# A change to a kernel

A Trainium2 kernel in Tile. Each change is traced through the code before it is run; then its result is given, and at the end why.

## The inputs

From the reference program:

~~~python
D_MODEL = 2048
BATCH = 1
SEQ = 256
DEPTH = 2
CHUNK = 64
Q_BLOCK = 128
CONV_DIM = D_MODEL
CONV_WIDTH = 31
N_HEADS = 16
QK_NOPE = 128
QK_ROPE = 64
QK_HEAD = QK_NOPE + QK_ROPE
V_HEAD = 128
MLA_DIM = N_HEADS * V_HEAD
Q_LORA = 512
KV_LORA = 512
ROPE_THETA = 10000.0
EPS = 1e-6
IN_SIZES = (CONV_DIM, CONV_DIM, CONV_DIM, Q_LORA, KV_LORA, QK_ROPE, MLA_DIM, D_MODEL, D_MODEL)
IN_DIM = 3 * CONV_DIM + Q_LORA + KV_LORA + QK_ROPE + MLA_DIM + 2 * D_MODEL
kernel_name = "hybrid_conformer_mla_gated_merge"
_drawn_inputs = setup_inputs
def setup_inputs(seed: int = 0) -> dict:
    key = jax.random.key(seed)
    ks = jax.random.split(key, 24)
    f32 = jnp.float32
    def nrm(k, shape, scale):
        return jax.random.normal(k, shape, f32) * scale
    def gain(k, shape):
        return 1.0 + 0.02 * jax.random.normal(k, shape, f32)
    x = jax.random.normal(ks[0], (BATCH, SEQ, D_MODEL), f32)
    offsets = jax.random.randint(ks[1], (BATCH, 1), 0, 1024, dtype=jnp.int32)
    positions = offsets + jnp.arange(SEQ, dtype=jnp.int32)[None, :]
    return {
        "x": x,
        "positions": positions,
        "norm_g": gain(ks[2], (DEPTH, D_MODEL)),
        "w_in": nrm(ks[3], (DEPTH, D_MODEL, IN_DIM), D_MODEL ** -0.5),
        "conv_w": nrm(ks[4], (DEPTH, CONV_WIDTH, CONV_DIM), CONV_WIDTH ** -0.5),
        "conv_b": nrm(ks[5], (DEPTH, CONV_DIM), 0.02),
        "conv_ln_g": gain(ks[6], (DEPTH, CONV_DIM)),
        "conv_ln_b": nrm(ks[7], (DEPTH, CONV_DIM), 0.02),
        "q_a_g": gain(ks[8], (DEPTH, Q_LORA)),
        "w_uq": nrm(ks[9], (DEPTH, Q_LORA, N_HEADS * QK_HEAD), Q_LORA ** -0.5),
        "kv_a_g": gain(ks[10], (DEPTH, KV_LORA)),
        "w_ukv": nrm(ks[11], (DEPTH, KV_LORA, N_HEADS * (QK_NOPE + V_HEAD)), KV_LORA ** -0.5),
        "q_norm_g": gain(ks[12], (DEPTH, QK_HEAD)),
        "k_norm_g": gain(ks[13], (DEPTH, QK_HEAD)),
        "w_proj_conv": nrm(ks[14], (DEPTH, CONV_DIM, D_MODEL), CONV_DIM ** -0.5),
        "w_proj_mla": nrm(ks[15], (DEPTH, MLA_DIM, D_MODEL), MLA_DIM ** -0.5),
        "w_out": nrm(ks[16], (DEPTH, D_MODEL, D_MODEL), D_MODEL ** -0.5),
    }
def setup_inputs(seed=0):
    import zlib
    import numpy as np
    out = dict(_drawn_inputs(seed))
    spreads = {}
    factors = {'norm_g': 6.338,
     'conv_b': 4.653,
     'conv_ln_g': 8.0,
     'conv_ln_b': 8.0,
     'q_a_g': 8.0,
     'kv_a_g': 8.0,
     'q_norm_g': 8.0,
     'k_norm_g': 8.0}
    for name, (base, spread) in spreads.items():
        noise = np.random.default_rng([zlib.crc32(name.encode()), seed]).standard_normal(out[name].shape)
        drawn = base * np.exp(spread * noise) if base else spread * noise
        out[name] = __import__('jax').numpy.asarray(drawn.astype(out[name].dtype))
    for name, factor in factors.items():
        out[name] = (out[name] * factor).astype(out[name].dtype)
    return out
~~~

## The kernel

This version passes the check below. Parts that the changes do not touch are left out, as marked.

~~~python
from collections import deque
from contextlib import ExitStack
import numpy as np
import concourse.bass as bass
import concourse.tile as tile
from concourse import mybir
from concourse._compat import with_exitstack
from concourse.masks import make_identity
F32 = mybir.dt.float32
F32R = mybir.dt.float32r
I32 = mybir.dt.int32
AF = mybir.ActivationFunctionType
ALU = mybir.AluOpType
AX = mybir.AxisListType
PSUM = bass.MemoryType.PSUM
P = 128
T = 2
SEQ = 256
D = 2048
NCT = D // P
DEPTH = 2
CONV_W = 31
PAD = CONV_W - 1
N_HEADS = 16
NOPE = 128
ROPE = 64
HALF = ROPE // 2
QK = NOPE + ROPE
# ... lines 29 to 36 stand in the diff
O_A, O_GLU, O_CGATE = 0, D, 2 * D
O_DOWN = 3 * D
O_MGATE = O_DOWN + DOWN
# ... lines 40 to 50 stand in the diff
    pi = Fraction(
        "3.14159265358979323846264338327950288419716939937510582097494459230781640628620899"
    )
    rest, out = 1 / (2 * pi), []
    for i in range(REVOLUTION_PIECES):
        unit = Fraction(1, 1 << (12 * (i + 1)))
        n = int(rest / unit)
        out.append(float(n * unit))
        rest -= n * unit
    return out
def blocks_of_layer():
    s = {"win": [], "wuq": [], "wukv": [], "wpc": [], "wpm": [], "wo": []}
    for _, n in DOWN_BLOCKS:
        s["win"].append(n)
    s["win"] += [512] * 24
    s["wuq"] = [2 * QK] * NPAIR
    s["wukv"] = [2 * (NOPE + VH)] * NPAIR
    for w in ("wpc", "wpm", "wo"):
# ... lines 69 to 75 stand in the diff
    layer_c = pool("layer_c", 1)
    raw_p = pool("raw", 3)
    split_p = pool("split", 3)
    big = pool("big", 6)
    uv_p = pool("uv", 9)
    work = pool("work", 1)
    work2 = pool("work2", 2)
    wide_p = pool("wide", 4)
    small = pool("small", 2)
    dram = pool("dram", 1, space=bass.MemoryType.DRAM)
    acc_p = pool("acc", 4, space=PSUM)
    tp_p = pool("tp", 2, space=PSUM)
    s_p = pool("s", 1, space=PSUM)
    x1_dram = dram.tile([T, P, D], F32, name="x1_dram")
    streams = {"win": (win, 16), "wuq": (wuq, 4), "wukv": (wukv, 4), "wpc": (wpc, 16), "wpm": (wpm, 16), "wo": (wo, 16)}
    taken = {}
    pieces, splits = [], []
    def plan(layer, stream):
        ap, nk = streams[stream]
        i, at = taken.get((layer, stream), (0, 0))
        n = blocks_of_layer()[stream][i]
        mine = []
        for g in range(nk // KG):
            size = P * KG * n
            pieces.append((ap[layer, at : at + size].rearrange("(p k c) -> p k c", p=P, k=KG), n))
            at += size
            for h in range(KG // KS):
                splits.append((len(pieces) - 1, h, n))
                mine.append(len(splits) - 1)
        taken[layer, stream] = (i + 1, at)
# ... lines 106 to 118 stand in the diff
            return
        piece, h, n = splits[i]
        load(piece)
        r = loaded[piece][:, h * KS : (h + 1) * KS, :]
        hi = split_p.tile([P, KS, n], F32R, tag="hi", name=f"hi{i}")
        lo = split_p.tile([P, KS, n], F32R, tag="lo", name=f"lo{i}")
        with tc.high_priority(offset=SPLIT_SOONER):
            nc.scalar.copy(hi, r)
            nc.vector.tensor_sub(lo, r, hi.bitcast(F32))
        done[i] = hi, lo
        for a in range(1, LOAD_AHEAD + 1):
            load(piece + a)
    attn, fill = deque(), deque()
    budget = {"fill": 0.0, "rate": 0.0}
    def background():
        if attn:
            attn.popleft()()
        budget["fill"] = min(budget["fill"] + budget["rate"], 4.0)
# ... lines 137 to 146 stand in the diff
            (f[1] if isinstance(f, tuple) else f)()
    def product(planned, stat, evacuate):
        nk, n, mine = planned
        pts = [acc_p.tile([P, 512], F32, tag="acc", name=f"acc{mine[0]}_{t}") for t in range(T)]
        for j, i in enumerate(mine):
            for a in range(SPLIT_AHEAD + 1):
                split(i + a)
            hi, lo = done[i]
            for t in range(T):
                for kk in range(KS):
                    k = j * KS + kk
                    sh, sl = stat(k, t)
                    first, last = k == 0, k == nk - 1
                    nc.tensor.matmul(pts[t][:, :n], sh, hi[:, kk, :], start=first, stop=False)
                    nc.tensor.matmul(pts[t][:, :n], sh, lo[:, kk, :], start=False, stop=False)
                    nc.tensor.matmul(pts[t][:, :n], sl, hi[:, kk, :], start=False, stop=last)
# ... lines 163 to 167 left out
    def stat_of(hi, lo):
        return lambda k, t: (hi[:, k, t * P : (t + 1) * P], lo[:, k, t * P : (t + 1) * P])
    def rsqrt(y, ms):
        shape = list(ms.shape)
        t = (wide_p if shape[-1] > 8 else work).tile(shape, F32, tag="w" if shape[-1] > 8 else f"rsq{shape[-1]}", name="rsq_t")
        yi, ti = y.bitcast(I32), t.bitcast(I32)
        nc.vector.tensor_scalar(ti, ms.bitcast(I32), 1, None, op0=ALU.logical_shift_right)
        nc.vector.tensor_scalar(yi, ti, -1.0, RSQRT_SEED, op0=ALU.mult, op1=ALU.add)
        for _ in range(3):
            nc.vector.tensor_mul(t, y, y)
            nc.vector.scalar_tensor_tensor(t, t, -0.5, ms, op0=ALU.mult, op1=ALU.mult)
            nc.vector.scalar_tensor_tensor(y, t, 1.5, y, op0=ALU.add, op1=ALU.mult)
    def rms_factor(out_ap, sums, n):
        ms = small.tile(list(sums.shape), F32, tag=f"ms{sums.shape[-1]}", name="ms")
        nc.vector.tensor_scalar(ms, sums, 1.0 / n, EPS, op0=ALU.mult, op1=ALU.add)
        rsqrt(out_ap, ms)
    ident = const.tile([P, P], F32, name="ident")
# ... lines 185 to 198 stand in the diff
        n = T * HALF
        invf_t = const.tile([P, HALF], F32, name="invf_t")
        nc.gpsimd.dma_start(invf_t, invf.partition_broadcast(P))
        pos_t = const.tile([P, T], I32, name="pos_t")
        nc.gpsimd.dma_start(pos_t, pos)
        posf = const.tile([P, T], F32, name="posf")
        nc.vector.tensor_copy(posf, pos_t)
        ang = const.tile([P, T, HALF], F32, name="ang")
        for t in range(T):
            nc.vector.tensor_scalar(ang[:, t, :], invf_t, posf[:, t : t + 1], None, op0=ALU.mult)
        ah = const.tile([P, T, HALF], F32R, name="ang_hi")
        nc.vector.tensor_copy(ah, ang)
        al = const.tile([P, T, HALF], F32, name="ang_lo")
        nc.vector.tensor_sub(al, ang, ah.bitcast(F32))
        turn = const.tile([P, T, HALF], F32, name="turn")
        whole = const.tile([P, T, HALF], F32, name="whole")
        frac = const.tile([P, T, HALF], F32, name="frac")
        big_half = 1.5 * 2.0**23
        def reduce_to(dst, src, scale):
            nc.vector.tensor_scalar(whole, src, scale, big_half, op0=ALU.mult, op1=ALU.add)
            nc.vector.tensor_scalar(whole, whole, -big_half, None, op0=ALU.add)
            nc.vector.scalar_tensor_tensor(dst, src, scale, whole, op0=ALU.mult, op1=ALU.subtract)
        first = True
        for piece in revolution_pieces():
            for a in (ah.bitcast(F32), al):
                reduce_to(turn if first else frac, a, piece)
                if not first:
                    nc.vector.tensor_add(turn, turn, frac)
                first = False
        for dst, shift in ((sin2, 0.0), (cos2, 0.25)):
            nc.vector.tensor_scalar(frac, turn, shift, None, op0=ALU.add)
            reduce_to(ang, frac, 1.0)
            for h in range(2):
                nc.scalar.activation(dst[:, :, h, :], ang, AF.Sin, scale=2.0 * np.pi)
    rinv_x = const.tile([P, T], F32, name="rinv_x")
    ss_x = const.tile([P, T, 4], F32, name="ss_x")
    def sum_x():
        tot = small.tile([P, T], F32, tag="totx", name="totx")
        nc.vector.reduce_sum(tot, ss_x, axis=AX.X)
# ... lines 238 to 247 stand in the diff
        )
    def first_sums():
# ... lines 250 to 256 stand in the diff
    for l in range(DEPTH):
        last_layer = l == DEPTH - 1
        C = consts[l]
        col = lambda base, i=0, C=C: C[:, base + i : base + i + 1]
        order = [("down", i, "win") for i in range(len(DOWN_BLOCKS))] + [("glu", 0, "win")]
        for b in range(NPAIR):
            order += [("uq", b, "wuq"), ("ukv", b, "wukv")]
            if b + 1 < 8:
                order.append(("glu", b + 1, "win"))
        for kind, s in (("mgate", "win"), ("gmla", "win"), ("pmla", "wpm"), ("gconv", "win"), ("cgate", "win"), ("pconv", "wpc"), ("wout", "wo")):
            order += [(kind, i, s) for i in range(4)]
        planned = [(k, i, plan(l, s)) for k, i, s in order]
# ... lines 269 to 282 stand in the diff
        def down_after(down=down, qkc=qkc, ss_d=ss_d, r_d=r_d, kpe=kpe, ccq=ccq, ssq_t=ssq_t, gqk=gqk, row=row, C=C):
            for t in range(T):
                for i, (a, n) in enumerate(((0, LORA), (LORA, LORA), (2 * LORA, ROPE))):
                    junk = work.tile([P, 512], F32, tag="junk", name="junk")
                    nc.scalar.activation(junk[:, :n], down[:, t, a : a + n], AF.Square, accum_out=ss_d[:, i, t : t + 1])
            rms_factor(r_d.rearrange("p a t -> p (a t)"), ss_d[:, 0:2, :].rearrange("p a t -> p (a t)"), LORA)
            for i in range(2):
                for t in range(T):
                    d = down[:, t, i * LORA : (i + 1) * LORA]
                    nc.vector.scalar_tensor_tensor(
                        d, d, r_d[:, i, t : t + 1], row[:, i * LORA : (i + 1) * LORA], op0=ALU.mult, op1=ALU.mult
                    )
            for c in range(0, 8, 2):
                tp = tp_p.tile([P, 2, SEQ], F32, tag="tp", name="tp_d")
                for j in range(2):
                    for t in range(T):
                        nc.tensor.transpose(
                            tp[:, j, t * P : (t + 1) * P], down[:, t, (c + j) * P : (c + j + 1) * P], ident
                        )
                nc.scalar.copy(qkc[:, 0, c : c + 2, :], tp)
                nc.vector.tensor_sub(qkc[:, 1, c : c + 2, :], tp, qkc[:, 0, c : c + 2, :].bitcast(F32))
            def gained(dst, table, base):
                g = row[:, base : base + ROPE].unsqueeze(1).broadcast_to([P, T, ROPE])
                nc.vector.tensor_mul(dst, table.rearrange("p t h d -> p t (h d)"), g)
            gained(ccq, cos2, R_KR)
            gained(ssq_t, sin2, R_KR)
            ka = work.tile([P, T, ROPE], F32, tag="qa", name="ka")
            kb = work.tile([P, T, ROPE], F32, tag="qb", name="kb")
            kp = down[:, :, 2 * LORA :]
            nc.vector.tensor_mul(ka, kp, ccq)
            nc.vector.tensor_mul(kb, kp, ssq_t)
            nc.vector.tensor_sub(kpe[:, :, :HALF], ka[:, :, :HALF], kb[:, :, HALF:])
# ... lines 315 to 329 stand in the diff
            [pv[:, 1536 + i * 512 : 2048 + i * 512].rearrange("p (t h d) -> p t h d", t=T, h=2) for i in (2 * j, 2 * j + 1)]
            for j in range(2)
        ]
        o_sb = big.tile([P, N_HEADS, SEQ], F32, tag="big", name=f"o_sb{l}")
        rinv = layer_c.tile([P, T, N_HEADS], F32, tag="rinv", name="rinv")
        pairs = {}
        def pair_of(b, pairs=pairs, v_split=v_split):
# ... lines 337 to 343 stand in the diff
                )
            return pairs[b]
        def uq_evac(b, t, ps, pair_of=pair_of):
            p = pair_of(b)
            nc.scalar.copy(p["q"][:, t].rearrange("p h d -> p (h d)"), ps)
            for h in range(2):
                junk = work.tile([P, 512], F32, tag="junk", name="junk")
                nc.scalar.activation(
                    junk[:, :QK], ps[:, h * QK : (h + 1) * QK], AF.Square, accum_out=p["ss"][:, 0, t, h : h + 1]
                )
        def ukv_evac(b, t, ps, pair_of=pair_of):
            p = pair_of(b)
# ... lines 356 to 366 stand in the diff
                ss, q, k = p["ss"], p["q"], p["k"]
                nc.vector.tensor_add(ss[:, 1], ss[:, 1], ss_d[:, 2, :].unsqueeze(2).broadcast_to([P, T, 2]))
                r = small.tile([P, 2, T, 2], F32, tag="r_p", name="r_p")
                flat = lambda a: a.rearrange("p a t h -> p (a t h)")
                rms_factor(flat(r), flat(ss), QK)
                rs = small.tile([P, T, 2], F32, tag="rs_p", name="rs_p")
# ... lines 373 to 422 stand in the diff
                nc.vector.tensor_mul(nb, nb, st["rs"])
                pr = work.tile([P, 2 * P + 2 * SEQ], F32, tag="pr", name="pr")
                sums = small.tile([P, T, 2], F32, tag="sums", name="sums")
                at = 0
                st["pr"] = []
                for t, s, nkeys in ((0, s0, P), (1, s1, SEQ)):
                    for h in range(2):
                        dst = pr[:, at : at + nkeys]
                        nc.scalar.activation(
                            dst, s[:, h, :], AF.Exp,
                            bias=nb[:, t, h : h + 1], scale=st["rs"][:, t, h : h + 1],
                            accum_out=sums[:, t, h : h + 1],
                        )
                        st["pr"].append(dst)
                        at += nkeys
                nc.vector.reciprocal(rinv[:, :, 2 * b : 2 * b + 2], sums)
            def turn_p():
                pr = st["pr"]
                tp0 = tp_p.tile([P, 2, SEQ], F32, tag="tp", name="tp_p0")
                tp1 = tp_p.tile([P, 2, P], F32, tag="tp", name="tp_p1")
                for h in range(2):
                    nc.tensor.transpose(tp0[:, h, :P], pr[h], ident)
                for h in range(2):
                    nc.tensor.transpose(tp0[:, h, P:], pr[2 + h][:, :P], ident)
                for h in range(2):
                    nc.tensor.transpose(tp1[:, h, :], pr[2 + h][:, P:], ident)
                for dst, src in ((slice(0, SEQ), tp0), (slice(SEQ, SEQ + P), tp1)):
                    nc.scalar.copy(pt_h[:, :, dst], src)
                    nc.vector.tensor_sub(pt_l[:, :, dst], src, pt_h[:, :, dst].bitcast(F32))
            def values():
                o_ps = tp_p.tile([P, 2, SEQ], F32, tag="tp", name="o_ps")
                pt, v = (pt_h, pt_l), (p["vh"], p["vl"])
                for h in range(2):
                    todo = [(0, 0, 0), (1, 0, 0), (1, 1, 0), (1, 0, 1), (0, 1, 0), (0, 0, 1)]
                    for n, (kt, i, j) in enumerate(todo):
                        queries = slice(0, SEQ) if kt == 0 else slice(SEQ, SEQ + P)
                        nc.tensor.matmul(
                            o_ps[:, h, kt * P :], v[j][:, kt, h, :], pt[i][:, h, queries],
                            start=n == 0, stop=n == len(todo) - 1,
                        )
# ... lines 463 to 471 stand in the diff
        glu_tp = {}
        def glu_evac(b, t, ps, us=us, glu_tp=glu_tp):
            r = rinv_x[:, t : t + 1]
            su = wide_p.tile([P, 2, 256], F32, tag="w", name="su")
            sg, u = su[:, 0], su[:, 1]
            nc.scalar.activation(sg, ps[:, 256:], AF.Sigmoid, scale=r)
            nc.vector.scalar_tensor_tensor(u, ps[:, :256], r, sg, op0=ALU.mult, op1=ALU.mult)
            if t == 0:
                glu_tp[b] = tp_p.tile([P, 2, SEQ], F32, tag="tp", name="tp_u")
            for j in range(2):
                nc.tensor.transpose(glu_tp[b][:, j, t * P : (t + 1) * P], u[:, j * P : (j + 1) * P], ident)
            if t == T - 1:
                ut = uv_p.tile([P, 2, PAD + SEQ], F32, tag="uv", name="u_t")
                nc.gpsimd.memset(ut[:, :, :PAD], 0.0)
                nc.scalar.copy(ut[:, :, PAD:], glu_tp.pop(b))
                us[b] = ut
        def conv(b, us=us, vs=vs, s1=s1, C=C):
            def tap(k):
                if k == 0:
                    vs[b] = uv_p.tile([P, 2, PAD + SEQ], F32, tag="uv", name="v_t")
                u, v = us[b], vs[b]
                for j in range(2):
                    ct = 2 * b + j
# ... lines 495 to 505 stand in the diff
                            nc.vector.tensor_copy(s1, v[:, j, :SEQ])
                        else:
                            nc.vector.tensor_add(s1, s1, v[:, j, :SEQ])
                    us.pop(b)
# ... lines 510 to 517 stand in the diff
                mu = tp_p.tile([P, SEQ], F32, tag="tp", name="mu")
                nc.tensor.matmul(mu, ones, s1, start=True, stop=True)
                nc.vector.tensor_copy(mu_sb, mu)
            def centre(b):
                v = vs[b][:, :, :SEQ]
                nc.vector.tensor_sub(v, v, wide(mu_sb))
                if b == 0:
                    nc.scalar.activation(s2, v, AF.Square)
                else:
                    sq = wide_p.tile([P, 2, SEQ], F32, tag="w", name="sq")
                    nc.scalar.activation(sq, v, AF.Square)
                    nc.vector.tensor_add(s2, s2, sq)
            def var():
                ps = tp_p.tile([P, SEQ], F32, tag="tp", name="var")
                for j in range(2):
                    nc.tensor.matmul(ps, ones, s2[:, j, :], start=j == 0, stop=j == 1)
                nc.vector.tensor_scalar(ms, ps, EPS, None, op0=ALU.add)
                rsqrt(rstd, ms)
            def apply(b):
                v = vs[b][:, :, :SEQ]
                nc.vector.tensor_mul(v, v, wide(rstd))
                for j in range(2):
                    ct = 2 * b + j
                    nc.scalar.activation(
                        v[:, j, :], v[:, j, :], AF.Silu,
                        bias=C[:, C_LB + ct : C_LB + ct + 1], scale=C[:, C_LG + ct : C_LG + ct + 1],
                    )
            fill.append((0.8, mean))
            for b in range(8):
                fill.append((1.2, lambda b=b: centre(b)))
            fill.append((4.5, var))
            for b in range(8):
                fill.append((0.7, lambda b=b: apply(b)))
        keep = {}
        def four(evac_src, dst_hi, dst_lo, c, t):
            tp = tp_p.tile([P, 4, P], F32, tag="tp", name="tp4")
            for j in range(4):
                nc.tensor.transpose(tp[:, j, :], evac_src[:, j * P : (j + 1) * P], ident)
            sl = (slice(None), slice(4 * c, 4 * c + 4), slice(t * P, (t + 1) * P))
            nc.scalar.copy(dst_hi[sl], tp)
            nc.vector.tensor_sub(dst_lo[sl], tp, dst_hi[sl].bitcast(F32))
        def mgate_evac(c, t, ps, keep=keep, o_sb=o_sb, rinv=rinv):
            if c == 0 and t == 0:
                keep["o"] = [big.tile([P, NCT, SEQ], F32R, tag="big", name=f"oT{i}") for i in range(2)]
            g = wide_p.tile([P, 4, P], F32, tag="w", name="gate")
            heads = slice(4 * c, 4 * c + 4)
            nc.scalar.activation(g, ps.rearrange("p (h d) -> p h d", h=4), AF.Silu, scale=rinv_x[:, t : t + 1])
            nc.vector.tensor_mul(g, g, rinv[:, t, heads].unsqueeze(2).broadcast_to([P, 4, P]))
            tp = tp_p.tile([P, 4, P], F32, tag="tp", name="tp_mg")
            for j in range(4):
                nc.tensor.transpose(tp[:, j, :], g[:, j, :], ident)
            z = o_sb[:, heads, t * P : (t + 1) * P]
            nc.vector.tensor_mul(z, tp, z)
            if t == T - 1:
                hi, lo = (a[:, heads, :] for a in keep["o"])
                nc.scalar.copy(hi, o_sb[:, heads, :])
                nc.vector.tensor_sub(lo, o_sb[:, heads, :], hi.bitcast(F32))
        def gmla_evac(c, t, ps, keep=keep):
            if c == 0 and t == 0:
                keep["ym"] = big.tile([P, T, D], F32, tag="big", name="ym")
            nc.scalar.activation(keep["ym"][:, t, c * 512 : (c + 1) * 512], ps, AF.Sigmoid, scale=rinv_x[:, t : t + 1])
# ... lines 579 to 581 left out
        def gconv_evac(c, t, ps, keep=keep):
            if c == 0 and t == 0:
                keep["sc"] = big.tile([P, T, D], F32, tag="big", name="sc")
            nc.scalar.activation(keep["sc"][:, t, c * 512 : (c + 1) * 512], ps, AF.Sigmoid, scale=rinv_x[:, t : t + 1])
        def cgate_evac(c, t, ps, keep=keep, vs=vs):
            if c == 0 and t == 0:
                keep["yc"] = [big.tile([P, NCT, SEQ], F32R, tag="big", name=f"ycT{i}") for i in range(2)]
            g = wide_p.tile([P, 512], F32, tag="w", name="gate")
            nc.scalar.activation(g, ps, AF.Silu, scale=rinv_x[:, t : t + 1])
            tp = tp_p.tile([P, 4, P], F32, tag="tp", name="tp_cg")
            for j in range(4):
                nc.tensor.transpose(tp[:, j, :], g[:, j * P : (j + 1) * P], ident)
            for i in range(2):
                v = vs[2 * c + i][:, :, t * P : (t + 1) * P]
                nc.vector.tensor_mul(v, tp[:, 2 * i : 2 * i + 2, :], v)
            if t == T - 1:
                hi, lo = keep["yc"]
                for b in (2 * c, 2 * c + 1):
                    v = vs[b][:, :, :SEQ]
                    nc.scalar.copy(hi[:, 2 * b : 2 * b + 2, :], v)
                    nc.vector.tensor_sub(lo[:, 2 * b : 2 * b + 2, :], v, hi[:, 2 * b : 2 * b + 2, :].bitcast(F32))
        def pconv_evac(c, t, ps, keep=keep):
            if c == 0 and t == 0:
                keep["y"] = [big.tile([P, NCT, SEQ], F32R, tag="big", name=f"yT{i}") for i in range(2)]
            blk = slice(c * 512, (c + 1) * 512)
            g = wide_p.tile([P, 512], F32, tag="w", name="gate")
# ... lines 608 to 610 left out
        def wout_evac(c, t, ps, keep=keep, l=l, last_layer=last_layer):
            blk = slice(c * 512, (c + 1) * 512)
            xt = wide_p.tile([P, 512], F32, tag="w", name="xres")
            nc.gpsimd.dma_start(xt, (x if l == 0 else x1_dram)[t, :, blk])
            nc.vector.tensor_add(xt, ps, xt)
            if last_layer:
                nc.sync.dma_start(out[t, :, blk], xt)
                return
            nc.gpsimd.dma_start(x1_dram[t, :, blk], xt)
            if c == 0 and t == 0:
                keep["h"] = [big.tile([P, NCT, SEQ], F32R, tag="big", name=f"hT{i}") for i in range(2)]
            junk = work.tile([P, 512], F32, tag="junk", name="junk")
            nc.scalar.activation(junk, xt, AF.Square, accum_out=ss_x[:, t, c : c + 1])
            tp = tp_p.tile([P, 4, P], F32, tag="tp", name="tp_h")
            for j in range(4):
                nc.tensor.transpose(tp[:, j, :], xt[:, j * P : (j + 1) * P], ident)
# ... lines 627 to 633 stand in the diff
                    lo[:, ct, t * P : (t + 1) * P], tp[:, j, :], g, a.bitcast(F32), op0=ALU.mult, op1=ALU.subtract
                )
        for kind, i, pl in planned:
            if kind == "down":
                if l == 0 and i == 0:
                    first_sums()
                elif i == 0:
                    sum_x()
                product(pl, stat_of(h_hi, h_lo), lambda t, ps, i=i: down_evac(i, t, ps))
                if l == 0 and i == 0:
                    rope_tables()
                if i == len(DOWN_BLOCKS) - 1:
                    down_after()
            elif kind == "glu":
# ... lines 648 to 650 left out
            elif kind == "uq":
                product(pl, lambda k, t: (qkc[:, 0, k, t * P : (t + 1) * P], qkc[:, 1, k, t * P : (t + 1) * P]),
                        lambda t, ps, i=i: uq_evac(i, t, ps))
            elif kind == "ukv":
                product(pl, lambda k, t: (qkc[:, 0, 4 + k, t * P : (t + 1) * P], qkc[:, 1, 4 + k, t * P : (t + 1) * P]),
                        lambda t, ps, i=i: ukv_evac(i, t, ps))
                attention(i)
                if i == NPAIR - 1:
                    layernorm()
            elif kind == "mgate":
                budget["rate"] = 1.2
                if i == 3:
                    drain(attn)
                product(pl, stat_of(h_hi, h_lo), lambda t, ps, i=i: mgate_evac(i, t, ps))
            elif kind == "gmla":
                product(pl, stat_of(h_hi, h_lo), lambda t, ps, i=i: gmla_evac(i, t, ps))
            elif kind == "pmla":
                product(pl, stat_of(*keep["o"]), lambda t, ps, i=i: pmla_evac(i, t, ps))
            elif kind == "gconv":
                product(pl, stat_of(h_hi, h_lo), lambda t, ps, i=i: gconv_evac(i, t, ps))
            elif kind == "cgate":
# ... lines 672 to 674 left out
            elif kind == "pconv":
# ... lines 676 to 680 left out
def _blocked(w, widths):
    k, at, out = w.shape[0] // (KG * P), 0, []
    for n in widths:
        b = w[:, at : at + n].reshape(k, KG, P, n).transpose(0, 2, 1, 3)
        out.append(b.reshape(-1))
        at += n
    return np.concatenate(out)
def _columns():
    cols = [np.arange(O_DOWN, O_DOWN + DOWN)]
    for b in range(8):
        cols += [np.arange(O_A + 256 * b, O_A + 256 * (b + 1)), np.arange(O_GLU + 256 * b, O_GLU + 256 * (b + 1))]
    for o in (O_MGATE, O_GMLA, O_GCONV, O_CGATE):
        cols.append(np.arange(o, o + D))
    return np.concatenate(cols)
def _layout(inp):
    f = lambda n: np.asarray(inp[n])
    bl = blocks_of_layer()
    cols = _columns()
    x = f("x").reshape(SEQ, D)
    pc = lambda v: v.reshape(NCT, P).T
# ... lines 701 to 725 stand in the diff
        "wukv": both("w_ukv", "wukv"),
        "wpc": both("w_proj_conv", "wpc"),
        "wpm": both("w_proj_mla", "wpm"),
# ... lines 729 to 735 stand in the diff
    import concourse.bacc as _bacc
    from concourse.bass_utils import run_bass_kernel_spmd as _run
    nc = _bacc.Bacc("TRN2", target_bir_lowering=False, num_devices=1)
    arrays, args = {}, []
    for name, a in _layout(inputs).items():
        a = np.ascontiguousarray(a)
        arrays[f"in_{name}"] = a
        args.append(nc.dram_tensor(f"in_{name}", a.shape, mybir.dt.from_np(a.dtype), kind="ExternalInput").ap())
    args.append(nc.dram_tensor("out_0", (T, P, D), F32, kind="ExternalOutput").ap())
    with tile.TileContext(nc, schedule_with_timeline_sim=True) as tc:
        trunk(tc, *args)
    r = _run(nc, [arrays], core_ids=[0])
    return r.results[0]["out_0"].reshape(1, SEQ, D)
~~~

## The check

Each version is built for the chip and then run in the instruction-level simulator with its race detector on. The run must end, and the outputs must be finite and agree with the reference within bounds. A version can fail by a data race, a semaphore race, a deadlock, NaN or inf, wrong values, a read of memory that it has not written, or a refusal by the build. The simulator fills memory that was never written with NaN and refuses most reads of bytes that still belong to an earlier tile. Tile gives a tile its slot at its first write; tiles of one tag take their slots in the order in which the code first writes them, while other ready work may be reordered; a deadlock over slots is found when the kernel is built.

## Change 1, to the kernel above

~~~diff
--- before.py
+++ after.py
@@ -29,8 +29,8 @@
 VH = 128
 LORA = 512
 DOWN = 2 * LORA + ROPE
-HALF_QK = QK // 2
 NPAIR = N_HEADS // 2
+CHUNK = 64
 EPS = 1e-6
 MASKED = -3.0e38
 RSQRT_SEED = float(0x5F3759DF)
@@ -40,11 +40,12 @@
 O_GCONV = O_MGATE + D
 O_GMLA = O_GCONV + D
 DOWN_BLOCKS = ((0, 384), (384, 384), (768, 320))
-C_G, C_CB, C_LG, C_LB, C_QG, C_KG, C_CW = 0, 16, 32, 48, 64, 66, 68
+C_CB, C_LG, C_LB, C_QG, C_KG, C_CW = 0, 16, 32, 48, 49, 50
 C_N = C_CW + NCT * CONV_W
 R_QA, R_KVA, R_QR, R_KR, R_N = 0, LORA, 2 * LORA, 2 * LORA + ROPE, 2 * LORA + 2 * ROPE
 KG = 4
 KS = 2
+N_WARM = 30
 REVOLUTION_PIECES = 6
 def revolution_pieces():
     from fractions import Fraction
@@ -69,7 +70,7 @@
         s[w] = [512] * 4
     return s
 @with_exitstack
-def trunk(ctx: ExitStack, tc: tile.TileContext, xT, x, pos, win, wuq, wukv, wpc, wpm, wo, cst, rows, masks, invf, out):
+def trunk(ctx: ExitStack, tc: tile.TileContext, xT, x, g_in, pos, win, wuq, wukv, wpc, wpm, wo, cst, rows, invf, out):
     nc = tc.nc
     pool = lambda name, bufs, **kw: ctx.enter_context(tc.tile_pool(name=name, bufs=bufs, **kw))
     const = pool("const", 1)
@@ -106,13 +107,17 @@
         return nk, n, mine
     loaded, done = {}, {}
     LOAD_AHEAD, SPLIT_AHEAD = 2, 2
-    SPLIT_SOONER, FILL_LATER = 100, 500
+    SPLIT_SOONER = 100
     def load(i):
         if i >= len(pieces) or i in loaded:
             return
         ap, n = pieces[i]
         t = raw_p.tile([P, KG, n], F32, tag="raw", name=f"raw{i}")
-        nc.sync.dma_start(t, ap)
+        step = KS if i == 0 else KG
+        for k in range(0, KG, step):
+            if i == 0:
+                load_x(k // step)
+            nc.sync.dma_start(t[:, k : k + step, :], ap[:, k : k + step, :])
         loaded[i] = t
     def split(i):
         if i >= len(splits) or i in done:
@@ -137,10 +142,7 @@
         while fill and budget["fill"] > 0:
             cost, f = fill.popleft()
             budget["fill"] -= cost
-            before = tc.cur_priority
-            tc.cur_priority = before + FILL_LATER
             f()
-            tc.cur_priority = before
     def drain(q):
         while q:
             f = q.popleft()
@@ -185,14 +187,18 @@
     make_identity(nc, ident)
     ones = const.tile([P, P], F32, name="ones")
     nc.vector.memset(ones, 1.0 / D)
-    consts = []
-    for l in range(DEPTH):
-        c = const.tile([P, C_N], F32, name=f"cst{l}")
-        nc.gpsimd.dma_start(c, cst[l])
-        consts.append(c)
+    ones_r = const.tile([P, P], F32R, name="ones_r")
+    nc.scalar.copy(ones_r, ones)
+    warm = tp_p.tile([P, P], F32, tag="tp", name="warm")
+    for i in range(N_WARM):
+        nc.tensor.matmul(warm, ones_r, ones_r, start=i == 0, stop=i == N_WARM - 1)
+    gains = const.tile([P, DEPTH, NCT], F32, name="gains")
+    nc.sync.dma_start(gains, g_in)
     x_in = big.tile([P, NCT, SEQ], F32, tag="big", name="x_in")
-    for g in range(4):
-        nc.scalar.dma_start(x_in[:, 4 * g : 4 * g + 4, :], xT[:, 4 * g : 4 * g + 4, :])
+    x_chunks = [(0, 2), (2, 4), (4, 8), (8, 12), (12, 16)]
+    def load_x(i):
+        a, b = x_chunks[i]
+        nc.sync.dma_start(x_in[:, a:b, :], xT[:, a:b, :])
     cos2 = const.tile([P, T, 2, HALF], F32, name="cos2")
     sin2 = const.tile([P, T, 2, HALF], F32, name="sin2")
     def rope_tables():
@@ -238,10 +244,16 @@
         rms_factor(rinv_x, tot, D)
     h_hi = big.tile([P, NCT, SEQ], F32R, tag="big", name="h_hi")
     h_lo = big.tile([P, NCT, SEQ], F32R, tag="big", name="h_lo")
-    for a in range(3):
-        load(a)
+    load(0)
+    for i in range(2, len(x_chunks)):
+        load_x(i)
+        load(i - 1)
+    consts = []
+    for l in range(DEPTH):
+        c = const.tile([P, C_N], F32, name=f"cst{l}")
+        consts.append(c)
     for c in range(NCT):
-        g = consts[0][:, C_G + c : C_G + c + 1]
+        g = gains[:, 0, c : c + 1]
         nc.scalar.activation(h_hi[:, c, :], x_in[:, c, :], AF.Copy, scale=g)
         nc.vector.scalar_tensor_tensor(
             h_lo[:, c, :], x_in[:, c, :], g, h_hi[:, c, :].bitcast(F32), op0=ALU.mult, op1=ALU.subtract
@@ -250,7 +262,7 @@
         for t in range(T):
             for c in range(4):
                 xt = wide_p.tile([P, 512], F32, tag="w", name="xres")
-                nc.gpsimd.dma_start(xt, x[t, :, c * 512 : (c + 1) * 512])
+                nc.sync.dma_start(xt, x[t, :, c * 512 : (c + 1) * 512])
                 junk = work.tile([P, 512], F32, tag="junk", name="junk")
                 nc.scalar.activation(junk, xt, AF.Square, accum_out=ss_x[:, t, c : c + 1])
         sum_x()
@@ -269,14 +281,15 @@
         down_row = big.tile([P, T * DOWN + R_N], F32, tag="big", name=f"down{l}")
         down = down_row[:, : T * DOWN].rearrange("p (t n) -> p t n", t=T)
         row = down_row[:, T * DOWN :]
-        nc.gpsimd.dma_start(row, rows[l].partition_broadcast(P))
+        nc.sync.dma_start(row, rows[l].partition_broadcast(P))
+        nc.sync.dma_start(C, cst[l])
         qkc = big.tile([P, 2, 8, SEQ], F32R, tag="big", name=f"qkc{l}")
         ss_d = small.tile([P, 3, T], F32, tag="ss_d", name="ss_d")
         r_d = small.tile([P, 2, T], F32, tag="r_d", name="r_d")
         kpe = layer_c.tile([P, T, ROPE], F32, tag="kpe", name="kpe")
         ccq = layer_c.tile([P, T, ROPE], F32, tag="ccq", name="ccq")
         ssq_t = layer_c.tile([P, T, ROPE], F32, tag="ssq_t", name="ssq_t")
-        gqk = layer_c.tile([P, 2], F32, tag="gqk", name="gqk")
+        gqk = layer_c.tile([P, 1], F32, tag="gqk", name="gqk")
         def down_evac(i, t, ps, down=down):
             at, n = DOWN_BLOCKS[i]
             nc.scalar.activation(down[:, t, at : at + n], ps, AF.Copy, scale=rinv_x[:, t : t + 1])
@@ -315,15 +328,11 @@
             nc.vector.tensor_add(kpe[:, :, HALF:], kb[:, :, :HALF], ka[:, :, HALF:])
             gained(ccq, cos2, R_QR)
             gained(ssq_t, sin2, R_QR)
-            nc.vector.tensor_mul(gqk, C[:, C_QG : C_QG + 2], C[:, C_KG : C_KG + 2])
-        qk_t = big.tile([P, 4, 2, 2, SEQ], F32R, tag="big", name=f"qk_t{l}")
-        msk = wide_p.tile([P, 2, SEQ], F32, tag="w", name="msk")
-        nc.gpsimd.dma_start(msk[HALF_QK : HALF_QK + 2], masks)
-        for i in (0, 2):
-            for h in range(2):
-                nc.gpsimd.tensor_copy(
-                    qk_t[HALF_QK : HALF_QK + 2, i, 1, h, :], msk[HALF_QK : HALF_QK + 2, i // 2, :]
-                )
+            nc.vector.tensor_mul(gqk, C[:, C_QG : C_QG + 1], C[:, C_KG : C_KG + 1])
+        qk_t = big.tile([P, 13 * SEQ], F32R, tag="big", name=f"qk_t{l}")
+        nope_t = qk_t[:, : 8 * SEQ].rearrange("p (i h s) -> p i h s", i=4, h=2)
+        rope_t = qk_t[:, 8 * SEQ : 12 * SEQ].rearrange("p (i h s) -> p i h s", i=2, h=2)
+        rope_l = qk_t[:, 12 * SEQ :]
         pv = big.tile([P, 3584], F32R, tag="big", name=f"pv{l}")
         pt_h, pt_l = (pv[:, i * 768 : (i + 1) * 768].rearrange("p (h q) -> p h q", h=2) for i in range(2))
         v_split = [
@@ -337,7 +346,8 @@
             if b not in pairs:
                 pairs[b] = dict(
                     q=work2.tile([P, T, 2, QK], F32, tag="q", name="q"),
-                    k=work2.tile([P, T, 2, QK], F32, tag="k", name="k"),
+                    k=work2.tile([P, T, 2, NOPE], F32, tag="k", name="k"),
+                    r=work2.tile([P, 2, T, 2, ROPE], F32, tag="r", name="r"),
                     vh=v_split[b % 2][0],
                     vl=v_split[b % 2][1],
                     ss=small.tile([P, 2, T, 2], F32, tag="ss_p", name="ss_p"),
@@ -356,11 +366,11 @@
             v = ps.rearrange("p (h a d) -> p h a d", h=2, a=2)
             nc.scalar.copy(p["vh"][:, t], v[:, :, 1, :])
             nc.vector.tensor_sub(p["vl"][:, t], v[:, :, 1, :], p["vh"][:, t].bitcast(F32))
-            nc.scalar.copy(p["k"][:, t, :, :NOPE], v[:, :, 0, :])
+            nc.scalar.copy(p["k"][:, t], v[:, :, 0, :])
             for h in range(2):
                 junk = work.tile([P, 512], F32, tag="junk", name="junk")
                 nc.scalar.activation(junk[:, :NOPE], v[:, h, 0, :], AF.Square, accum_out=p["ss"][:, 1, t, h : h + 1])
-        def attention(b, pair_of=pair_of, ss_d=ss_d, kpe=kpe, ccq=ccq, ssq_t=ssq_t, gqk=gqk, qk_t=qk_t, o_sb=o_sb, pt_h=pt_h, pt_l=pt_l, rinv=rinv):
+        def attention(b, pair_of=pair_of, ss_d=ss_d, kpe=kpe, ccq=ccq, ssq_t=ssq_t, gqk=gqk, nope_t=nope_t, rope_t=rope_t, rope_l=rope_l, o_sb=o_sb, pt_h=pt_h, pt_l=pt_l, rinv=rinv):
             p = pair_of(b)
             st = {}
             def stats():
@@ -373,50 +383,62 @@
                 nc.vector.tensor_scalar(rs, r[:, 0], float(QK**-0.5), None, op0=ALU.mult)
                 st["rs"] = rs
                 rk = r[:, 1].unsqueeze(3)
-                nc.vector.tensor_mul(k[:, :, :, :NOPE], k[:, :, :, :NOPE], rk.broadcast_to([P, T, 2, NOPE]))
+                nc.vector.tensor_mul(k, k, rk.broadcast_to([P, T, 2, NOPE]))
                 nc.vector.tensor_mul(
-                    k[:, :, :, NOPE:], kpe.unsqueeze(2).broadcast_to([P, T, 2, ROPE]), rk.broadcast_to([P, T, 2, ROPE])
+                    p["r"][:, 1], kpe.unsqueeze(2).broadcast_to([P, T, 2, ROPE]), rk.broadcast_to([P, T, 2, ROPE])
                 )
                 qr = q[:, :, :, NOPE:]
                 qa = work.tile([P, T, 2, ROPE], F32, tag="qa", name="qa")
                 qb = work.tile([P, T, 2, ROPE], F32, tag="qb", name="qb")
                 nc.vector.tensor_mul(qa, qr, ccq.unsqueeze(2).broadcast_to([P, T, 2, ROPE]))
                 nc.vector.tensor_mul(qb, qr, ssq_t.unsqueeze(2).broadcast_to([P, T, 2, ROPE]))
+                qr = p["r"][:, 0]
                 nc.vector.tensor_sub(qr[:, :, :, :HALF], qa[:, :, :, :HALF], qb[:, :, :, HALF:])
                 nc.vector.tensor_add(qr[:, :, :, HALF:], qb[:, :, :, :HALF], qa[:, :, :, HALF:])
-            def turn(which, part):
+            halves = (slice(0, ROPE), slice(ROPE, 2 * ROPE))
+            def turn_nope(which):
                 src = p["qk"[which]]
-                lo_d, hi_d = part * HALF_QK, (part + 1) * HALF_QK
                 tp = tp_p.tile([P, 2, SEQ], F32, tag="tp", name="tp_qk")
                 for h in range(2):
                     for t in range(T):
-                        nc.tensor.transpose(tp[:HALF_QK, h, t * P : (t + 1) * P], src[:, t, h, lo_d:hi_d], ident)
-                hi, lo = qk_t[:HALF_QK, 2 * which, part], qk_t[:HALF_QK, 2 * which + 1, part]
-                s = tp[:HALF_QK]
+                        nc.tensor.transpose(tp[:, h, t * P : (t + 1) * P], src[:, t, h, :NOPE], ident)
+                hi, lo = nope_t[:, 2 * which], nope_t[:, 2 * which + 1]
                 if which == 0:
-                    g = gqk[:HALF_QK, part : part + 1]
-                    nc.scalar.activation(hi, s, AF.Copy, scale=g)
-                    nc.vector.scalar_tensor_tensor(lo, s, g, hi.bitcast(F32), op0=ALU.mult, op1=ALU.subtract)
+                    nc.scalar.activation(hi, tp, AF.Copy, scale=gqk)
+                    nc.vector.scalar_tensor_tensor(lo, tp, gqk, hi.bitcast(F32), op0=ALU.mult, op1=ALU.subtract)
                 else:
-                    nc.scalar.copy(hi, s)
-                    nc.vector.tensor_sub(lo, s, hi.bitcast(F32))
+                    nc.scalar.copy(hi, tp)
+                    nc.vector.tensor_sub(lo, tp, hi.bitcast(F32))
+            def turn_rope(which):
+                src = p["r"][:, which]
+                tp = tp_p.tile([P, SEQ], F32, tag="tp", name="tp_rope")
+                for t in range(T):
+                    nc.tensor.transpose(tp[:, t * P : (t + 1) * P], src[:, t].rearrange("p h d -> p (h d)"), ident)
+                for h in range(2):
+                    own, other = halves[h], halves[1 - h]
+                    nc.scalar.copy(rope_t[own, which, h, :], tp[own])
+                    if which == 0:
+                        nc.vector.tensor_sub(rope_t[other, 0, h, :], tp[own], rope_t[own, 0, h, :].bitcast(F32))
+                    else:
+                        nc.scalar.copy(rope_t[other, 1, h, :], tp[own])
+                        nc.vector.tensor_sub(rope_l[own], tp[own], rope_t[own, 1, h, :].bitcast(F32))
             def scores():
                 s0 = s_p.tile([P, 2, P], F32, tag="s0", name="s0")
                 s1 = s_p.tile([P, 2, SEQ], F32, tag="s1", name="s1")
                 for t, s, nkeys in ((0, s0, P), (1, s1, SEQ)):
+                    qs, ks = slice(t * P, (t + 1) * P), slice(0, nkeys)
                     for h in range(2):
-                        n = 0
-                        for part in range(2):
-                            for qi, ki in ((0, 2), (1, 2), (0, 3)):
-                                rows_n = HALF_QK + (2 if part == 1 and (qi, ki) == (0, 2) else 0)
-                                nc.tensor.matmul(
-                                    s[:, h, :],
-                                    qk_t[:rows_n, qi, part, h, t * P : (t + 1) * P],
-                                    qk_t[:rows_n, ki, part, h, :nkeys],
-                                    start=n == 0,
-                                    stop=n == 5,
-                                )
-                                n += 1
+                        own = halves[h]
+                        terms = [
+                            (rope_t[:, 0, h, qs], rope_t[:, 1, h, ks]),
+                            (nope_t[:, 0, h, qs], nope_t[:, 2, h, ks]),
+                            (nope_t[:, 0, h, qs], nope_t[:, 3, h, ks]),
+                            (nope_t[:, 1, h, qs], nope_t[:, 2, h, ks]),
+                            (rope_t[own, 0, h, qs], rope_l[own, ks]),
+                        ]
+                        for n, (qa, ka) in enumerate(terms):
+                            nc.tensor.matmul(s[:, h, :], qa, ka, start=n == 0, stop=n == len(terms) - 1)
+                    nc.vector.memset(s[:CHUNK, :, nkeys - CHUNK :], MASKED)
                 nb = small.tile([P, T, 2], F32, tag="nb", name="nb")
                 nc.vector.tensor_reduce(nb[:, 0], s0, axis=AX.X, op=ALU.max, negate=True)
                 nc.vector.tensor_reduce(nb[:, 1], s1, axis=AX.X, op=ALU.max, negate=True)
@@ -463,9 +485,9 @@
                 nc.scalar.copy(o_sb[:, 2 * b : 2 * b + 2, :], o_ps)
                 pairs.pop(b)
             attn.append(stats)
-            for which in range(2):
-                for part in range(2):
-                    attn.append(lambda which=which, part=part: turn(which, part))
+            for turn in (turn_rope, turn_nope):
+                for which in range(2):
+                    attn.append(lambda turn=turn, which=which: turn(which))
             attn.extend((scores, turn_p, values))
         us, vs = {}, {}
         s1 = layer_c.tile([P, SEQ], F32, tag="s1c", name="s1c")
@@ -495,11 +517,12 @@
                     w = C[:, C_CW + ct * CONV_W + k : C_CW + ct * CONV_W + k + 1]
                     dst, src = v[:, j, :SEQ], u[:, j, k : k + SEQ]
                     if k == 0:
-                        nc.vector.tensor_scalar(
+                        i = nc.vector.tensor_scalar(
                             dst, src, w, C[:, C_CB + ct : C_CB + ct + 1], op0=ALU.mult, op1=ALU.add
                         )
                     else:
-                        nc.vector.scalar_tensor_tensor(dst, src, w, dst, op0=ALU.mult, op1=ALU.add)
+                        i = nc.vector.scalar_tensor_tensor(dst, src, w, dst, op0=ALU.mult, op1=ALU.add)
+                    tc.keep_in_program_order(i)
                 if k == CONV_W - 1:
                     for j in range(2):
                         if b == 0 and j == 0:
@@ -510,8 +533,8 @@
             for k in range(CONV_W):
                 fill.append((0.7, lambda k=k: tap(k)))
         def layernorm(vs=vs, s1=s1, C=C):
-            s2 = work2.tile([P, 2, SEQ], F32, tag="q", name="s2")
-            stats = work2.tile([P, 3, SEQ], F32, tag="k", name="ln_stats")
+            s2 = work2.tile([P, 2, SEQ], F32, tag="k", name="s2")
+            stats = work2.tile([P, 3, SEQ], F32, tag="q", name="ln_stats")
             mu_sb, ms, rstd = (stats[:, i] for i in range(3))
             wide = lambda a: a.unsqueeze(1).broadcast_to([P, 2, SEQ])
             def mean():
@@ -627,7 +650,7 @@
             hi, lo = keep["h"]
             for j in range(4):
                 ct = 4 * c + j
-                g = consts[l + 1][:, C_G + ct : C_G + ct + 1]
+                g = gains[:, l + 1, ct : ct + 1]
                 a = hi[:, ct, t * P : (t + 1) * P]
                 nc.scalar.activation(a, tp[:, j, :], AF.Copy, scale=g)
                 nc.vector.scalar_tensor_tensor(
@@ -701,25 +724,18 @@
     cst = np.zeros((DEPTH, P, C_N), np.float32)
     rows = np.zeros((DEPTH, R_N), np.float32)
     for l in range(DEPTH):
-        for at, n in ((C_G, "norm_g"), (C_CB, "conv_b"), (C_LG, "conv_ln_g"), (C_LB, "conv_ln_b")):
+        for at, n in ((C_CB, "conv_b"), (C_LG, "conv_ln_g"), (C_LB, "conv_ln_b")):
             cst[l, :, at : at + NCT] = pc(f(n)[l])
         for at, n in ((C_QG, "q_norm_g"), (C_KG, "k_norm_g")):
-            g = f(n)[l]
-            cst[l, :HALF_QK, at] = g[:HALF_QK]
-            cst[l, :HALF_QK, at + 1] = 1.0
-            cst[l, : NOPE - HALF_QK, at + 1] = g[HALF_QK:NOPE]
+            cst[l, :, at] = f(n)[l, :NOPE]
         cst[l, :, C_CW:] = f("conv_w")[l].reshape(CONV_W, NCT, P).transpose(2, 1, 0).reshape(P, -1)
         rows[l] = np.concatenate([f("q_a_g")[l], f("kv_a_g")[l], f("q_norm_g")[l, NOPE:], f("k_norm_g")[l, NOPE:]])
-    masks = np.zeros((2, 2, SEQ), np.float32)
-    masks[0, 0, :64] = 1.0
-    masks[0, 1, 64:128] = MASKED
-    masks[1, 0, 128:192] = 1.0
-    masks[1, 1, 192:] = MASKED
     invf = (10000.0 ** (-(np.arange(0, ROPE, 2).astype(np.float64) / ROPE))).astype(np.float32)
     both = lambda n, s: np.stack([_blocked(f(n)[l], bl[s]) for l in range(DEPTH)])
     return {
         "xT": np.ascontiguousarray(x.reshape(SEQ, NCT, P).transpose(2, 1, 0)),
         "x": x.reshape(T, P, D),
+        "g": np.ascontiguousarray(f("norm_g").reshape(DEPTH, NCT, P).transpose(2, 0, 1)),
         "pos": np.ascontiguousarray(f("positions").reshape(T, P).T),
         "win": np.stack([_blocked(f("w_in")[l][:, cols], bl["win"]) for l in range(DEPTH)]),
         "wuq": both("w_uq", "wuq"),
@@ -729,7 +745,6 @@
         "wo": both("w_out", "wo"),
         "cst": cst,
         "rows": rows,
-        "masks": masks,
         "invf": invf,
     }
 def kernel(**inputs):
~~~

### Trace

1. Hunks in order.
- Constants: `HALF_QK` goes; `CHUNK`, `N_WARM` come; `C_G` goes, `C_QG, C_KG, C_CW` = 48, 49, 50.
- Signature: `g_in` added, `masks` removed.
- `load`: piece 0 in two DMAs, each after `load_x`. `FILL_LATER` removed.
- New `ones_r`, PSUM `warm` (tag tp), `gains`; `x_in` in five chunks; `cst` DMA moved into the layer loop; four DMAs move to sync.
- `gqk` [P,1]; `qk_t` becomes [P, 13*SEQ] with three views; `msk` removed.
- `k` shrinks to NOPE; new work2 tag r.
- `turn` becomes `turn_nope`, `turn_rope`; `scores` has five terms and a PSUM memset.
- `keep_in_program_order` on taps; tags of `s2` and `stats` swap; `wout_evac` reads `gains`; host layout follows.

2. Host side. The dict order xT, x, g, pos, win, wuq, wukv, wpc, wpm, wo, cst, rows, invf matches the signature. `g` is (P, DEPTH, NCT), element [p,l,c] = norm_g[l, c*128+p], as `pc` gave. Columns 0-15, 16-31, 32-47, 48, 49, 50 onward do not overlap.

3. Is all of `x_in` written before `h_hi` reads it? `load(0)`: step 2, k = 0 calls `load_x(0)` (0:2), k = 2 calls `load_x(1)` (2:4). The loop i = 2, 3, 4 gives 4:8, 8:12, 12:16 and `load(1)`, `load(2)`, `load(3)`. All 16 chunks precede the split loop.

4. `load(3)` is a fourth raw tile in a pool of 3. Is the sync queue stuck behind it? raw0 is released after splits 0 and 1, which need only the raw0 DMAs and `split_p` slots (`SPLIT_AHEAD` 2: splits 0, 1, 2, three slots). The `gains` DMA and `load_x(4)` come earlier in the code than `load(3)`. Later on sync come `row`, C and eight `xres` loads. `first_sums` reads `xres` on ScalarE, and the splits also use ScalarE, later in the code. A fixed program order would close a cycle: raw3 waits on split 1, behind the Square, behind `xres`, behind raw3. The cycle is open because Tile places raw3's first write only once a slot is free and reorders other ready work; the `xres` loads are of another tag and ready. The later raw loads behind which the `row` and C DMAs of layer 1 sit resolve the same way.

5. Who writes `C`? `nc.sync.dma_start(C, cst[l])` at the top of each layer, before `down_after`, taps and `apply`. The only reads ahead of that point were `C_G`, now `gains`. `consts[l + 1]` is no longer read in `wout_evac`.

6. `warm`: 30 float32r matmuls of `ones_r`, written by `nc.scalar.copy`, `start=i == 0`. Values 30*128/2048², finite, never read; its tp slot is released after the last matmul.

7. Pair tiles. `p["r"][:, 1]` gets kpe*rk, `p["r"][:, 0]` gets both rotated halves, all in `stats`, ahead of `turn_rope` in `attn`. `p["qk"[which]]` gives q (QK wide) or k (NOPE wide); `:NOPE` fits both. In-place `k *= rk` has identical APs. Tag r follows the lifetime of q and ends earlier (at `turn_rope`), with 2 bufs.

8. `turn_nope`: a [128,128] transpose per (h, t) into `tp` [P,2,256], one bank. `gqk` holds gq*gk for dimension p; applied once on the q side. `nope_t` indices 0..3 are q hi, q lo, k hi, k lo.

9. `turn_rope`: `src[:, t]` is [P, 2, 64], contiguous, so `tp` partitions 0-63 hold head 0 and 64-127 head 1. which = 0, h = 0: hi to `rope_t[0:64,0,0]`, lo to `rope_t[64:128,0,0]`; h = 1 mirrors. which = 1: hi on both halves, lo into `rope_l[own]`. Both h cover all 128 partitions of every view before `scores`.

10. Are partition-shifted writes legal? `tensor_sub(rope_t[other...], tp[own], rope_t[own...])` has both inputs starting on the same partition, one in PSUM, and an output starting at 64 or 0, 64 wide. The Trainium skill, page "VectorE: DVE Perf Modes", models input and output start quadrants separately, and its refusal concerns SBUF inputs with different starts; here one input is SBUF. For the shifted ScalarE copy the Trainium skill does not say. A refusal stays possible, unproven.

11. Score arithmetic. Term 1 over 128 rows: qhi*khi + qlo*khi. Terms 2-4: hi*hi, hi*lo, lo*hi on nope. Term 5: qhi*klo on `own` rows. Same three products as before. Term 1 has `start`; head 1's `start` clears bits in the shared bank after head 0's group is complete, data kept.

12. Term 5 has K = 64, at partition 0 for h = 0 and 64 for h = 1, both writing the bank of `s`. Is this two row tiles on one bank? The Trainium skill, page "PSUM — Partial Sum Buffer", states that TensorE writes from different row tiles of one tiling mode into one bank and quadrant collide. Sequence for t = 0: h0 terms 1-4 (full rows), h0 term 5 (rows 0-63), h1 terms 1-4 (full rows), h1 term 5 (rows 64-127). The two tiled matmuls are never adjacent; four full-array matmuls lie between, each using rows of both neighbours. The page on TensorE, "TensorE: Matmul & The Clock Gate", states that matmuls start and end in program order and that overlap of weight loads needs differing row groups. After h1 term 5 on s0 (rows 64-127) comes t = 1 term 1, full rows, on tile s1, another bank. A detector that flags any unsynchronised pair of different tile positions on one bank would report h0 term 5 against h1 term 5; the order of `terms`, with full-array matmuls between, removes the real overlap.

13. Mask. t = 0: queries 0-63, keys 64:128 set to MASKED; t = 1: queries 128-191, keys 192:256. This matches the removed `masks`. The memset is a 4-byte VectorE PSUM write after the group, ordered by Tile before `tensor_reduce`. Exp scale: `rs` = r*0.072; r is an inverse rms of q, whose size is near 8 through `q_a_g`, so rs is about 0.009 and -3e38*rs stays finite; Exp gives 0. The next pair's `start` overwrites the region.

14. Space. `qk_t` falls from 16 KiB to 13 KiB, tag big stays 16 KiB. Tag k: 3 KiB to 2 KiB, twice; tag r: 2 KiB, twice; `stats` 3 KiB fits q, `s2` 2 KiB fits k. Net +2 KiB, plus 512 B `ones_r`, 128 B `gains`, minus 2*72 B. The total is not formed here. PSUM stays 4 + 2 + 2 banks.

15. `keep_in_program_order(i)` and the loss of `FILL_LATER` alter order only; the taps of one block and one `j` are one dependent chain on `v[:, j, :SEQ]`. `layernorm` takes the same two tags as before. The removed `msk` block carried no wait used elsewhere.

16. Weighing. No certain fault appears. Possible ones, by order met: a refusal at build (shifted writes, space), a slot deadlock at `load(3)`, a bank conflict at term 5. The riskiest access is `(rope_t[own, 0, h, qs], rope_l[own, ks])`, closed by its place last in `terms` with full-row matmuls separating the two row tiles. The forecast is a pass, with the bank conflict the likeliest alternative.

Verdict before the run: it passes the check (chance of passing: 62 in 100).

### Result

The version read memory that it had not written, or went out of bounds.

~~~text
RuntimeError: Attempt to read data for sbuf tensor x_in_139 (id: 10) accessed memory that's uninitialized
~~~

## Trying a fix

The message says that a read of `x_in` met bytes never written. `load_x(0)` and `load_x(1)`, which write chunks 0:2 and 2:4, are called only inside `load(0)`, after the guard `if i >= len(pieces) or i in loaded: return`. `pieces` is filled by `plan`, first called inside the layer loop. At the early `load(0)` it is empty, so the call returns; the loop then writes only 4:16. The `h_hi` copies read c = 0 to 3 unwritten. The line at fault is `load_x(k // step)` behind that guard; the old early loads were harmless no-ops. Layer 0 must be planned first, which keeps the interleaving. Then `load(1)` to `load(3)` become real too; `load(3)` would want a fourth slot of three before any split is written, so it is left to `split`.

~~~diff
--- before.py
+++ after.py
@@ -245,8 +245,17 @@
     h_hi = big.tile([P, NCT, SEQ], F32R, tag="big", name="h_hi")
     h_lo = big.tile([P, NCT, SEQ], F32R, tag="big", name="h_lo")
+    order = [("down", i, "win") for i in range(len(DOWN_BLOCKS))] + [("glu", 0, "win")]
+    for b in range(NPAIR):
+        order += [("uq", b, "wuq"), ("ukv", b, "wukv")]
+        if b + 1 < 8:
+            order.append(("glu", b + 1, "win"))
+    for kind, s in (("mgate", "win"), ("gmla", "win"), ("pmla", "wpm"), ("gconv", "win"), ("cgate", "win"), ("pconv", "wpc"), ("wout", "wo")):
+        order += [(kind, i, s) for i in range(4)]
+    first_plan = [(k, i, plan(0, s)) for k, i, s in order]
     load(0)
     for i in range(2, len(x_chunks)):
         load_x(i)
-        load(i - 1)
+        if i <= LOAD_AHEAD + 1:
+            load(i - 1)
     consts = []
     for l in range(DEPTH):
@@ -271,12 +280,5 @@
         C = consts[l]
         col = lambda base, i=0, C=C: C[:, base + i : base + i + 1]
-        order = [("down", i, "win") for i in range(len(DOWN_BLOCKS))] + [("glu", 0, "win")]
-        for b in range(NPAIR):
-            order += [("uq", b, "wuq"), ("ukv", b, "wukv")]
-            if b + 1 < 8:
-                order.append(("glu", b + 1, "win"))
-        for kind, s in (("mgate", "win"), ("gmla", "win"), ("pmla", "wpm"), ("gconv", "win"), ("cgate", "win"), ("pconv", "wpc"), ("wout", "wo")):
-            order += [(kind, i, s) for i in range(4)]
-        planned = [(k, i, plan(l, s)) for k, i, s in order]
+        planned = first_plan if l == 0 else [(k, i, plan(l, s)) for k, i, s in order]
         down_row = big.tile([P, T * DOWN + R_N], F32, tag="big", name=f"down{l}")
         down = down_row[:, : T * DOWN].rearrange("p (t n) -> p t n", t=T)
~~~

With layer 0 planned, `load(0)` runs its body and writes chunks 0:2 and 2:4, so all 16 chunks of `x_in` precede the `h_hi` reads. Pieces 0, 1 and 2 fill exactly the three raw slots; piece 3 is loaded after splits 0 and 1, as before. Layer 1 is still planned at its own start, so its order stands. No tile is added. The remaining risk is a fault in the new score or rope code that the early stop hid. Chance of passing: 80 in 100.

The patched version failed with a data race.

~~~text
PsumBankConflict: PSUM bank conflict (core 0): PE WRITE(s0_1266) and the earlier PE WRITE(s0_1266) both use PSUM bank 6, partitions 0-31, and nothing orders them: the earlier instruction is PE instruction #604 and engine PE is only synchronized with PE instructions through #585. PSUM collision: two Tensor Engine matmuls from different row tiles (stationary operands at SBUF partitions 0 and 64, tiling mode 64x128) write the same PSUM bank quadrant (partitions 0-127 and 0-127) without ordering. The PE array runs different row tiles of one tiling mode concurrently; on trn2 this is NRT error 1004 (PSUM_COLLISION) at 4 or more fp32 columns per matmul and silently wrong sums at 1-2 columns. Order the two with a semaphore wait, or put them on different banks. (neuron-cc's scheduler fences such pairs, in a pass concourse does not run; Tile serializes the accesses to each PSUM bank.)
[cut]
~~~

### A second try, on top of the first

The first fault is gone; a second one that it hid now shows. The message names two PE writes to `s0` in bank 6, with stationary operands at partitions 0 and 64 in tiling mode 64x128. These are the last terms of h = 0 and h = 1, `(rope_t[own, 0, h, qs], rope_l[own, ks])`, where `own` is 0:64 and then 64:128. The full-row matmuls between them are no semaphore wait, and queue order alone does not order different row tiles of one tiling mode. `s1` repeats the slip at t = 1. The term must use all 128 rows. `rope_t[:, 0, h]` holds q hi on `own` and q lo on `other`, so `rope_l` can hold the same head's k lo on both halves: one view per head, 14*SEQ in all.

~~~diff
--- before.py
+++ after.py
@@ -332,8 +332,8 @@
             gained(ssq_t, sin2, R_QR)
             nc.vector.tensor_mul(gqk, C[:, C_QG : C_QG + 1], C[:, C_KG : C_KG + 1])
-        qk_t = big.tile([P, 13 * SEQ], F32R, tag="big", name=f"qk_t{l}")
+        qk_t = big.tile([P, 14 * SEQ], F32R, tag="big", name=f"qk_t{l}")
         nope_t = qk_t[:, : 8 * SEQ].rearrange("p (i h s) -> p i h s", i=4, h=2)
         rope_t = qk_t[:, 8 * SEQ : 12 * SEQ].rearrange("p (i h s) -> p i h s", i=2, h=2)
-        rope_l = qk_t[:, 12 * SEQ :]
+        rope_l = qk_t[:, 12 * SEQ :].rearrange("p (h s) -> p h s", h=2)
         pv = big.tile([P, 3584], F32R, tag="big", name=f"pv{l}")
         pt_h, pt_l = (pv[:, i * 768 : (i + 1) * 768].rearrange("p (h q) -> p h q", h=2) for i in range(2))
@@ -424,5 +424,6 @@
                     else:
                         nc.scalar.copy(rope_t[other, 1, h, :], tp[own])
-                        nc.vector.tensor_sub(rope_l[own], tp[own], rope_t[own, 1, h, :].bitcast(F32))
+                        for half in (own, other):
+                            nc.vector.tensor_sub(rope_l[half, h, :], tp[own], rope_t[own, 1, h, :].bitcast(F32))
             def scores():
                 s0 = s_p.tile([P, 2, P], F32, tag="s0", name="s0")
@@ -431,5 +432,4 @@
                     qs, ks = slice(t * P, (t + 1) * P), slice(0, nkeys)
                     for h in range(2):
-                        own = halves[h]
                         terms = [
                             (rope_t[:, 0, h, qs], rope_t[:, 1, h, ks]),
@@ -437,5 +437,5 @@
                             (nope_t[:, 0, h, qs], nope_t[:, 3, h, ks]),
                             (nope_t[:, 1, h, qs], nope_t[:, 2, h, ks]),
-                            (rope_t[own, 0, h, qs], rope_l[own, ks]),
+                            (rope_t[:, 0, h, qs], rope_l[:, h, ks]),
                         ]
                         for n, (qa, ka) in enumerate(terms):
~~~

Every matmul into `s0` and `s1` now spans 128 rows, so no two row tiles meet in a bank. The added product is q lo times k lo of the same head, a part of the exact score. `qk_t` grows to 14 KiB, inside the 16 KiB slot of tag big. The shifted `tensor_sub` has the form of the q lo write, which already built. A further hidden fault past the scores remains possible. Chance of passing: 85 in 100.

The patched version passed the check.

The run confirms both repairs together: layer 0 planned early, and a fifth score term over 128 rows. It was not run on a chip. This cures both faults. The change's early `load(3)` and 64-row term are given up, with 1 KiB more in `qk_t` and one more `tensor_sub` per head in `turn_rope(1)`. No run tested `if i <= LOAD_AHEAD + 1:` alone, so its need is not proven. The second try's "The term must use all 128 rows" is too strict: as the message says, a semaphore wait between the two terms or a different bank for each would also do.

## Why change 1 failed

The first rule comes from the code: a call of `load` does nothing until `plan` has filled `pieces`. In the original kernel the early `load(a)` calls were equally empty, but four unconditional `nc.scalar.dma_start` calls filled `x_in`. For that fault the code settles that a chip would be harmed (not run): 512 of the 2048 features of `h_hi` and `h_lo` in layer 0 would come from stale SBUF.

The second rule is that TensorE writes from different row tiles of one tiling mode into one PSUM bank and quadrant need an order beyond the queue. The page "PSUM — Partial Sum Buffer" of the Trainium skill gives the collision, and Tile adds no wait between these two matmuls into one bank of one tile, only queue order. Before the change each score matmul started at partition 0, with `:rows_n`, so no second row tile existed. Whether the two terms would overlap on a chip with four full-row matmuls between them is not settled.

The trace in hindsight. Step 3 asked the right question and closed it falsely: "`load(0)`: step 2, k = 0 calls `load_x(0)` (0:2), k = 2 calls `load_x(1)` (2:4)." It entered the body of `load` without evaluating the guard.

Step 4 is false for the same reason: `load(1)`, `load(2)` and `load(3)` also return at once, so no fourth raw tile exists there and the cycle it examined cannot arise. The patched version makes two of these loads real and skips the third, so the runs do not settle whether an early `load(3)` blocks on a slot.

Step 12 found the pair of row tiles and even what a detector would report, but then took the full-row matmuls between them for an order: "the order of `terms`, with full-array matmuls between, removes the real overlap." The second run refused the pair.

Step 16 is false where it says "No certain fault appears" and where it calls the riskiest access "closed by its place last in `terms`". It did name the bank conflict as the likeliest alternative. The build refusal did not occur.

To carry over. When a change moves a required DMA into a helper that has an early return, evaluate the guard with the Python state at each call site, in tracing order. A call that was a harmless no-op before the change may now drop the only write ahead of a read. Do not count other matmuls between two row tiles of one tiling mode that write one PSUM bank and quadrant as an order: give the tiles a wait, separate banks or quadrants, or the same rows.
